# A change to a kernel

A Trainium2 kernel in raw Bass. Each change is traced through the code before it is run; then its result is given, and at the end why.

## The inputs

From the reference program:

~~~python
D_MODEL = 1024
BATCH = 1
SEQ = 512
DEPTH = 2
HEAD_DIM = 64
SWA_HEADS = 6
SWA_WIDTH = SWA_HEADS * HEAD_DIM
DILATED_BRANCHES = ((128, 1), (512, 4), (2048, 16))
SWA_BLOCK = 128
S5_CHANNELS = 256
S5_GROUP = 16
S5_GROUPS = S5_CHANNELS // S5_GROUP
S5_STATE = 64
S5_DT_MIN = 1e-3
S5_DT_MAX = 1e-1
MLA_HEADS = 6
MLA_NOPE = 64
MLA_ROPE = 32
MLA_QK = MLA_NOPE + MLA_ROPE
MLA_V = 64
MLA_WIDTH = MLA_HEADS * MLA_V
MLA_Q_LORA = 256
MLA_KV_LORA = 128
ROPE_THETA = 10000.0
ATTN_BLOCK = 128
D_MIX = SWA_WIDTH + S5_CHANNELS + MLA_WIDTH
IN_SPLITS = (SWA_WIDTH, SWA_WIDTH, SWA_WIDTH, S5_CHANNELS, MLA_Q_LORA, MLA_KV_LORA, MLA_ROPE)
IN_COLS = 3 * SWA_WIDTH + S5_CHANNELS + MLA_Q_LORA + MLA_KV_LORA + MLA_ROPE
T5_BUCKETS = 32
T5_MAX_DISTANCE = 2048
PEER_KEYS = 128
PEER_EXPERTS = PEER_KEYS * PEER_KEYS
PEER_HEADS = 8
PEER_TOPK = 16
PEER_DKEY = 256
PEER_BLOCK = 128
EPS = 1e-6
kernel_name = "hybrid_swa_s5_mla_peer_trunk"
~~~

The reference program's inputs, by name, type and shape:

~~~text
x: float32 [1, 512, 1024]
c: float32 [1, 1024]
w_in: float32 [2, 1024, 1824]
w_out: float32 [2, 1024, 1024]
mix_gain: float32 [2, 1024]
norm1_gain: float32 [2, 1024]
norm2_gain: float32 [2, 1024]
w_ada: float32 [2, 1024, 6144]
b_ada: float32 [2, 6144]
rel_bias: float32 [6, 32]
swa_q_gain: float32 [2, 64]
swa_k_gain: float32 [2, 64]
mla_q_lora_gain: float32 [2, 256]
mla_kv_lora_gain: float32 [2, 128]
w_uq: float32 [2, 256, 576]
w_ukv: float32 [2, 128, 768]
mla_q_gain: float32 [2, 96]
mla_k_gain: float32 [2, 96]
s5_a_re: float32 [2, 16, 64]
s5_a_im: float32 [2, 16, 64]
s5_b_re: float32 [2, 16, 64, 16]
s5_b_im: float32 [2, 16, 64, 16]
s5_c_re: float32 [2, 16, 16, 64]
s5_c_im: float32 [2, 16, 16, 64]
s5_d: float32 [2, 256]
s5_log_dt: float32 [2, 16]
w_glu: float32 [2, 256, 256]
b_glu: float32 [2, 256]
peer_wq: float32 [2, 1024, 2048]
peer_subkeys: float32 [2, 8, 2, 128, 128]
peer_u: float32 [2, 16384, 1024]
peer_v: float32 [2, 16384, 1024]
~~~

## The kernel

This version passes the check below. Parts that the changes do not touch are left out, as marked.

~~~python
import itertools
import math
from contextlib import ExitStack
import numpy as np
import concourse.bass as bass
from concourse import mybir
ALU = mybir.AluOpType
ACT = mybir.ActivationFunctionType
AX = mybir.AxisListType
F32 = mybir.dt.float32
I32 = mybir.dt.int32
U32 = mybir.dt.uint32
P = 128
D = 1024
KD = D // P
S = 512
T = S // P
DEPTH = 2
TILES = DEPTH * T
# ... lines 20 to 35 left out
PH = 8
TOPK = 16
SLOTS = PH * TOPK
# ... lines 39 to 41 left out
LARGEST = 4
GUESTS = {4: (5,), 6: (7,)}
HOSTED = [g for j in sorted(GUESTS) for g in GUESTS[j]]
HOST_OF = {g: j for j in GUESTS for g in GUESTS[j]}
OWN = [j for j in range(TILES) if j not in HOSTED]
GROUPS_OF = [(1, 1, 2, 3, 1)] + [(1, 2, 4, 1) if j in GUESTS else (2, 2, 3, 1) for j in range(1, TILES)]
LOT = LARGEST * TOPK
PAIRS = SLOTS // 2
RING = 8
KEPT = 3
FIRST = 4
# ... lines 53 to 70 left out
WIDE = 256
# ... lines 72 to 79 left out
CP_EYE, CP_SEL, CP_COS, CP_SIN, CP_MEANS, CP_LIST = 0, 128, 256, 320, 384, 424
# ... lines 81 to 86 left out
    mult = sum(((dist >= 0) & (dist % dil == 0) & (dist <= window)).astype(np.float32)
               for window, dil in BRANCHES)
# ... lines 89 to 128 left out
            self.due = next(self.work, None)
ADA_IN = {0: ((0, 0), (0, 1), (0, 2), (0, 4), (0, 3)), 1: ((0, 5),), T + 1: ((1, 5),)}
# ... lines 131 to 136 stand in the diff
def lots_before(j):
    return sum(len(g) for g in GROUPS_OF[:j])
def clocks():
    start, phase = [-LEAD], [0]
    for j in range(1, TILES + 1):
        start.append(max(phase[j - 1], start[j - 1] + PERIOD))
        phase.append(max(phase[j - 1] + PAIRS, start[j] + READY) if j < TILES else None)
    return start, phase
LEAD = 58
READY = 58
# ... lines 147 to 153 stand in the diff
FRONT = [START[j] - 8 if len(GUESTS.get(j, ())) == 2 else START[j] for j in range(TILES)]
SHIFT = 4
APACE = 0.86
STAGES = 4
CROWDED = 14
# ... lines 159 to 165 stand in the diff
    i, n = products(j)[p]
    if j not in GUESTS:
        return START[j] + (4 if i == 0 else 6 + i)
    if p == 0:
        return FRONT[j] + 4
    return FRONT[j] + 6.8 + APACE * (p - 1) + (0.9 * max(0, GUESTS[j].index(n)) if i == 0 else 0.9 * (len(GUESTS[j]) - 1))
def spilled():
    return [(i, g) for j in sorted(GUESTS) for i in range(6) for g in GUESTS[j]]
def evacuated():
    return {c: n + 1 for n, c in enumerate(c for j in OWN for c in products(j) if c != (0, j))}
def unfinished():
    return {c: n + 1 for n, c in enumerate(c for j in OWN for c in products(j) if c[1] != (j, *GUESTS.get(j, ()))[-1])}
def fold_at(k):
    return 3 if k in GUESTS else 0
def norm_clock(j):
    if j in HOSTED or j >= TILES:
        return []
    if j not in GUESTS:
        return [(at(j, 1), j)]
    return [(FRONT[j] + 1, j)] + [(FRONT[j] + 3.4 + 3 * n, g) for n, g in enumerate(GUESTS[j])]
def early_lots(j):
    return lots_of(j)[:-1] if j + 1 < TILES else lots_of(j)
def route_clock(j):
    clock, now = [], 0.0
# ... lines 190 to 202 stand in the diff
def ada_rows(j):
    return list(ADA_IN.get(j, ()))
# ... lines 205 to 208 left out
def chunk_order():
    order = []
    for j in range(TILES):
# ... lines 212 to 219 left out
def build(nc, a, out):
    outer = ExitStack()
    with outer:
# ... lines 223 to 239 left out
        HT = place("HT", [P, KD, P])
# ... lines 241 to 255 left out
        CPK = place("CPK", [P, CPW])
# ... lines 257 to 266 left out
        CAR = place("CAR", [P, 2, SJ])
# ... lines 268 to 277 left out
        eye = CPK[:, CP_EYE:CP_EYE + P]
        SEL = CPK[:, CP_SEL:CP_SEL + P]
        ring = [ringbuf[:, b, :] for b in range(RING)]
        ONE = place("ONE", [P, 8])
# ... lines 282 to 297 left out
        HM = place("HM", [P, D], offset=base + 31232)
# ... lines 299 to 334 left out
        STG = nc.alloc_sbuf_tensor_at("STG", [P, 2, WIDE], F32, offset=stage)
        NG = nc.alloc_sbuf_tensor_at("NG", [P, WIDE], F32, offset=stage + 8 * WIDE)
        WF = nc.alloc_sbuf_tensor_at("WF", [P, FIRST, CHUNK], F32, offset=FLOOR + 8192 * (RING - FIRST))
        PS = outer.enter_context(nc.psum_tensor("PS", [P, 8, 512], F32))
# ... lines 339 to 347 left out
        w_in = [sem(f"w_in{b}") for b in range(2 + FIRST)]
# ... lines 349 to 351 left out
        ring_in = [sem(f"ring_in{b}") for b in range(RING)]
        w_done = sem("w_done")
        keep_in, keep_done = sem("keep_in"), sem("keep_done")
        ad_dot, ad_ev, ad_mm, ad_out, ad_gain, modc = (
            sem(s) for s in ("ad_dot", "ad_ev", "ad_mm", "ad_out", "ad_gain", "modc"))
        k_act, k_dve, bw_tp, bw_ev, tab_f, tab = (sem(f"s5_{s}") for s in ("k_act", "k_dve", "bw_tp", "bw_ev", "tab_f", "tab"))
        ahead_in = [sem(f"ahead_in{b}") for b in range(AHEAD_SLOTS)]
        ahead_step, ahead_acc, ahead_mm, ahead_ev, ahead_gain, ng_in, one_set = (
            sem(f"ah_{s}") for s in ("step", "acc", "mm", "ev", "gain", "ng_in", "one_set"))
        rows_mm, g1_ev = sem("rows_mm"), sem("g1_ev")
        ahead_out = [sem(f"ahead_out{b}") for b in range(2)]
        modc_in, mod_in = sem("modc_in"), sem("mod_in")
# ... lines 364 to 374 left out
        lg, lmax, pexp, ptp, pev, omm, at_fin = (sem(f"at_{s}") for s in ("lg", "lmax", "pexp", "ptp", "pev", "omm", "fin"))
        mx_ss, mx_rs, mx_n, mx_tp, mx_ev, wo_res = (sem(f"mx_{s}") for s in ("ss", "rs", "n", "tp", "ev", "res"))
        n2_ss, n2_h, n2_tp, n2_ev = (sem(f"n2_{s}") for s in ("ss", "h", "tp", "ev"))
# ... lines 378 to 389 left out
        first = number[("wi", 1, 0)]
        slot, turn, before, held = [], [], [], {}
# ... lines 392 to 412 left out
        def input_made(eng, j, p):
# ... lines 414 to 416 left out
            else:
                eng.wait_ge(w_done, number[("wi", j, i)] + 1)
# ... lines 419 to 427 left out
        def ada_done(l, r):
            return out_count[ada_number[("ada", l, 4 * r + 3)]]
        def ada_dotted(eng, c):
            if c[2] // 4 < 2:
                eng.wait_ge(w_done, number[c] + 1)
# ... lines 433 to 439 left out
        def sp_program(sp):
            stores = {"xm": 0, "xf": 0}
            def chunk(c):
                kind, j, i = c
                n = number[c]
                if before[n] is not None:
                    sp.wait_ge(w_done, before[n] + 1)
# ... lines 447 to 458 left out
                sp.dma_start(weights(n)[:, 0:w], src).then_inc(w_in[slot[n]], 16)
# ... lines 460 to 489 left out
            def store_f(k):
                sp.wait_ge(x_done, k + 1)
                dst = xend[k] if k < T else out[0, (k - T) * P:(k - T + 1) * P, :]
                sp.dma_start(dst, HM[:, :]).then_inc(xf_out, 16)
# ... lines 494 to 514 left out
            def store_early(i, g):
# ... lines 516 to 519 left out
                sp.dma_start(fronts[HOSTED.index(g)][:, lo:lo + w], ST[:, e % STAGES, 0:w]).then_inc(early_out[e % STAGES], 16)
            def load_early(j):
                n = HOSTED.index(j)
                sp.wait_ge(s_mm, PH * j)
# ... lines 524 to 567 left out
            for j in range(TILES):
# ... lines 569 to 576 left out
                for c in mine:
                    if c == ("wi", T, 2):
# ... lines 579 to 581 left out
                        sp.wait_ge(n2_h, j)
                        for i, r in enumerate((2, 4, 3)):
                            sp.dma_start(ROWS[:, i, :], ahead[AHEAD.index(r)]).then_inc(mod_in, 16)
# ... lines 585 to 615 left out
                for b in range(HEADS + 1):
# ... lines 617 to 626 left out
                    if b >= 2:
                        sp.wait_ge(lmax, 12 * j + b - 1)
                    elif b == 1 or j == 1:
                        sp.wait_ge(lmax, 12 * j)
                    else:
                        sp.wait_ge(lmax, 12 * (j - 1) + 6)
# ... lines 633 to 660 left out
            store_f(TILES - 1)
            sp.wait_ge(xf_out, 16 * TILES)
        def pool_program(pool):
            pool.memset(ONE[:, :], 1.0).then_inc(one_set, 1)
            table = a["p_uv"]
            for n in range(TILES * SLOTS):
                k, s = divmod(n, SLOTS)
                for g, (h0, _) in enumerate(lots_of(k)):
                    if s == TOPK * h0:
                        pool.wait_ge(idx_done, lots_before(k) + g + 1)
# ... lines 671 to 678 stand in the diff
                    out=ring[n % RING], out_offset=None, in_=table,
                    in_offset=bass.IndirectOffsetOnAxis(ap=IDX[:, k % 2, s:s + 1], axis=0)).then_inc(ring_in[n % RING], 16)
        def pe_program(pe):
            def first_columns():
                for i in range(9):
                    if i < 8:
                        n = number[("ada", 0, i)]
                        pe.wait_ge(w_in[slot[n]], turn[n])
# ... lines 687 to 693 left out
                        last.then_inc(w_done, 1)
                    if i >= 1:
                        pe.wait_ge(ad_ev, i)
                        if i >= 3:
                            pe.wait_ge(ad_out, i - 2)
# ... lines 699 to 702 left out
            def ada_dot(c):
                n, m = number[c], ada_number[c]
                pe.wait_ge(w_in[slot[n]], turn[n])
# ... lines 706 to 711 left out
                last.then_inc(w_done, 1)
# ... lines 713 to 716 left out
            def ada_row(c, bank):
# ... lines 718 to 724 left out
                else:
                    last = pe.matmul(PS[:, bank, WIDE:2 * WIDE], SEL, ADP[:, :], start=True, stop=True)
                last.then_inc(ad_mm, 1)
            def reduce_ahead(r):
# ... lines 729 to 731 left out
                pe.wait_ge(ahead_acc, 2 * (r + 1))
                if r == 4:
# ... lines 734 to 747 stand in the diff
                pe.wait_ge(k_dve, 3 * (l + 1))
                for h in range(2):
                    for c in range(2):
                        last = pe.transpose(PS[:, 6 + h, c * P:(c + 1) * P],
                                            BBS[:, c, 4 * h:4 * h + 4, :].rearrange("p j g -> p (j g)"), eye)
                    last.then_inc(bw_tp, 1)
            def tile(j):
                l, t = divmod(j, T)
                kcols = slice(t * P, (t + 1) * P)
                guests = GUESTS.get(j, ())
# ... lines 758 to 769 left out
                if j in OWN:
                    yield FRONT[j] + 2
                    pe.wait_ge(q_ev, PH * j) if j else pe.wait_ge(ad_out, 8)
# ... lines 773 to 775 left out
                    pe.wait_ge(w_in[slot[n]], turn[n])
                    pe.wait_ge(n1_ev, KD * (j + 1))
                    channels(j, 4, 0)
                    yield FRONT[j] + 5
                    channels(j, 4, 1).then_inc(in_mm if guests else w_done, 1)
                    for m, g in enumerate(guests):
# ... lines 782 to 787 left out
                        pe.wait_ge(n1_ev, KD * (g + 1))
                        for h in range(2):
                            last = channels(g, 4 + (1 + m) % 2, h)
                        last.then_inc(w_done if g == guests[-1] else in_mm, 1)
# ... lines 792 to 795 left out
                pe.wait_ge(u_ev, OWN.index(j) + 1) if j in OWN else pe.wait_ge(ut_in, 16 * (HOSTED.index(j) + 1))
                if j >= 2:
                    pe.wait_ge(x_done, j - 1)
                if j >= 1:
                    pe.wait_ge(s_ev, PH * j)
# ... lines 801 to 818 left out
                if j in OWN:
                    for p, (i, m) in enumerate(products(j)):
# ... lines 821 to 824 left out
                        pe.wait_ge(w_in[slot[n]], turn[n])
# ... lines 826 to 830 left out
                        last.then_inc(in_mm if (i, m) in partly else w_done, 1)
# ... lines 832 to 841 left out
                more = beside(j)
# ... lines 843 to 856 left out
                pe.wait_ge(w_in[slot[n]], turn[n])
# ... lines 858 to 866 left out
                last.then_inc(w_done, 1)
# ... lines 868 to 882 left out
                def glu():
                    n = number[("glu", j, 0)]
                    pe.wait_ge(w_in[slot[n]], turn[n])
# ... lines 886 to 891 left out
                    last.then_inc(w_done, 1)
                def side_rows(h):
                    pe.wait_ge(s5_yb, j + 1)
                    pe.transpose(PS[:, 7, 384:512], YB[:, h, :], eye).then_inc(yb_tp, 1)
                width = (t + 1) * P
                def logits(i):
                    m = 12 * j + i
                    if i >= 2:
                        pe.wait_ge(lmax, m - 1)
# ... lines 901 to 914 left out
                def mix(i):
                    m = 12 * j + i
                    pe.wait_ge(pev, m + 1)
                    if i == HEADS:
                        pe.wait_ge(at_fin, 2 * j + 1)
# ... lines 920 to 925 left out
                for i in range(2 * HEADS + 2):
# ... lines 927 to 937 left out
                    if 2 <= i <= len(more) + 1:
                        pe.wait_ge(lmax, 12 * j + min(i, 2 * HEADS))
                        ada_row(more[i - 2], 4 + (i - 1) % 2)
                    if 1 <= i <= len(more):
                        if i >= 2:
                            pe.wait_ge(pev, 12 * j + i - 1)
                        ada_dot(more[i - 1])
# ... lines 945 to 950 left out
                    if i >= 2:
# ... lines 952 to 963 stand in the diff
                    yield at(j, 35 + i)
# ... lines 965 to 967 left out
                    else:
                        n = number[("wo", j, i)]
                        pe.wait_ge(w_in[slot[n]], turn[n])
                        wt, used = weights(n), w_done
                    if i == 0:
# ... lines 973 to 997 stand in the diff
                pe.wait_ge(n2_h, j + 1)
                for k in range(KD):
                    last = pe.transpose(PS[:, 4 + k // 4, k % 4 * P:(k % 4 + 1) * P],
                                        H2[:, j % 2, k * P:(k + 1) * P], eye)
                    if k % 4 == 3:
                        last.then_inc(n2_tp, 1)
                def score(i):
                    m = PH * j + i
# ... lines 1006 to 1028 stand in the diff
                score(PH - 1)
                if j == T - 1:
                    yield at(j, 55)
                    pe.wait_ge(s_ev, PH * (j + 1))
# ... lines 1033 to 1044 left out
            def pair(k, i):
                m = PAIRS * k + i
                n = 2 * m
                if m == 0:
                    pe.wait_ge(ahead_ev, len(AHEAD) - 1)
                    pe.wait_ge(ahead_gain, 1)
# ... lines 1051 to 1064 left out
            def fold_sides(k):
                pe.wait_ge(s_ev, PH * min(k + 2, TILES))
# ... lines 1067 to 1084 left out
        def act_program(act):
            link = Link(act, act_step)
            def first_columns():
                for i in range(9):
                    if i < 8:
                        act.wait_ge(w_done, number[("ada", 0, i)] + 1)
                        if i >= 1:
                            act.wait_ge(ad_mm, i)
                        act.activation(ADP[:, :], PS[:, 4 + 2 * (i % 2), 0:WIDE], ACT.Copy).then_inc(ad_ev, 1)
                    if i >= 1:
                        act.wait_ge(ad_mm, i)
                        r, at_ = divmod(i - 1, 4)
                        act.activation(MODC[:, 0, r, 2 * at_:2 * at_ + 2], PS[:, 5 + 2 * ((i - 1) % 2), 0:4:2],
                                       ACT.Copy).then_inc(ad_out, 1)
                    yield
            def ada_take(c):
# ... lines 1101 to 1103 left out
                act.activation(ADP[:, :], PS[:, 6, WIDE:2 * WIDE], ACT.Copy).then_inc(ad_ev, 1)
            def ada_keep(c, bank):
# ... lines 1106 to 1109 left out
                if r < 2:
                    act.activation(MODC[:, l, r, 2 * at_:2 * at_ + 2], PS[:, bank, WIDE:WIDE + 4:2],
                                   ACT.Copy).then_inc(ad_out, 1)
                elif r < 4:
                    mine = slice(32 * at_, 32 * at_ + 32)
                    act.activation(ROWS[mine, 2 * r - 4, :], PS[mine, bank, WIDE:2 * WIDE], ACT.Copy).then_inc(ad_out, 1)
                else:
                    act.activation(MOD[:, at_ * WIDE:(at_ + 1) * WIDE], PS[:, bank, WIDE:2 * WIDE],
                                   ACT.Copy).then_inc(ad_out, 1)
            def setup(l):
# ... lines 1120 to 1136 left out
                act.activation(CS[:, :, :], CS[:, :, :], ACT.Copy, scale=-1.0, bias=1.0).then_inc(tab, 1)
            def keep_ahead(r):
                if r == 0:
                    act.wait_ge(ahead_gain, 1)
                else:
# ... lines 1142 to 1148 stand in the diff
                act.wait_ge(g_in, lots_before(j) + g + 1)
                h0, h1 = lots_of(j)[g]
                gate = GATE[:, j % 2, TOPK * h0:TOPK * h1]
                act.activation(gate, gate, ACT.Exp).then_inc(g_exp, 1)
            def bw_evac(l):
                for h in range(2):
                    act.wait_ge(bw_tp, 2 * l + h + 1)
                    act.activation(BW[:, :, h, :], PS[:, 6 + h, 0:2 * P], ACT.Copy).then_inc(bw_ev, 1)
            def head(j, step):
                l = j // T
                x = XM[:, j % 2, :] if j in OWN else guest_x(HOST_OF[j])
                if step == 0:
# ... lines 1161 to 1166 left out
                    else:
                        act.wait_ge(xg_in, 16 * (HOSTED.index(j) + 1))
                        act.wait_ge(n1_tp, 2 * j)
                    act.activation(HM[:, :], x, ACT.Square, accum_out=VN[:, 0:1]).then_inc(n1_ss, 1)
                elif step == 1:
                    act.wait_ge(n1_rs, j + 1)
                    act.activation(HM[:, :], x, ACT.Copy, scale=RN[:, 0:1]).then_inc(n1_h, 1)
                elif step == 2:
                    if j in OWN and j:
                        act.wait_ge(w_done, number[("wq", j - 1, 7)] + 1)
# ... lines 1177 to 1184 left out
            def tile(j):
# ... lines 1186 to 1204 left out
                if j in OWN:
# ... lines 1206 to 1214 left out
                    for p, (i, n) in enumerate(products(j)):
# ... lines 1216 to 1233 left out
                        if p == 0:
                            if j >= 2:
                                act.wait_ge(folded, j - 1)
                            act.activation(UT[:, :, :].rearrange("p h n -> p (h n)"), made, ACT.Copy).then_inc(u_ev, 1)
# ... lines 1238 to 1251 left out
                        act.activation(dst, made, ACT.Copy).then_inc(wi_ev, 1)
# ... lines 1253 to 1257 left out
                else:
                    for step, lo in ((8, 768), (11, 0)):
                        yield from owe(at(j, step))
                        yield at(j, step)
                        act.wait_ge(prj_in, 16 * (HOSTED.index(j) + 1))
                        squares(lo)
                    yield from owe(math.inf)
                more = beside(j)
                act.wait_ge(at_rs, j + 1)
                for c, lo, hi in ((12, 768, 1024), (13, 1024, 1152)):
                    act.activation(PRJ[:, lo:hi], PRJ[:, lo:hi], ACT.Copy, scale=RS[:, c:c + 1]).then_inc(cn, 1)
# ... lines 1269 to 1282 left out
                act.wait_ge(w_done, number[("uk", j, 0)] + 1)
                if j == 1:
                    ahead_stored(act)
                act.activation(VM[:, t, :], PS[:, 7, 0:384], ACT.Copy).then_inc(v_ev, 1)
                for bank, lo, w in ((4, 0, 512), (5, 512, 448)):
                    act.activation(SQ[:, lo:lo + w], PS[:, bank, 0:w], ACT.Square).then_inc(sq3, 1)
# ... lines 1289 to 1304 left out
                def gate():
                    act.wait_ge(w_done, number[("glu", j, 0)] + 1)
# ... lines 1307 to 1315 left out
                def evac(i):
# ... lines 1317 to 1320 left out
                    act.activation(PT[:, i % 2, 0:width], PS[:, 6, 0:width], ACT.Copy).then_inc(pev, 1)
                tables = setup(1) if j == T - 1 else None
                for i in range(2 * HEADS + 2):
# ... lines 1324 to 1326 left out
                    if i < 2 * HEADS:
                        act.wait_ge(lmax, 12 * j + i + 1)
# ... lines 1329 to 1345 left out
                for c, lo, hi in ((0, 0, SWA), (1, SWA, SWA + S5C), (2, SWA + S5C, D)):
                    act.wait_ge(at_fin, 2 * j + (1, 1, 2)[c])
                    act.activation(SQ[:, lo:hi], HM[:, lo:hi], ACT.Square, accum_out=V0[:, c:c + 1]).then_inc(mx_ss, 1)
                yield at(j, 33)
                act.wait_ge(mx_rs, j + 1)
                for c, lo, hi in ((0, 0, SWA), (1, SWA, SWA + S5C), (2, SWA + S5C, D)):
                    act.activation(HM[:, lo:hi], HM[:, lo:hi], ACT.Copy, scale=RS[:, c:c + 1]).then_inc(mx_n, 1)
                yield at(j, 34)
# ... lines 1354 to 1364 stand in the diff
                yield at(j, 41)
                if j == 0:
                    keep_ahead(3)
                for b in range(2):
                    act.wait_ge(n2_tp, 2 * j + b + 1)
                    act.activation(HT[:, 4 * b:4 * b + 4, :].rearrange("p k n -> p (k n)"), PS[:, 4 + b, :],
                                   ACT.Copy).then_inc(n2_ev, 1)
                def score_ev(i):
                    act.wait_ge(s_mm, PH * j + i + 1)
                    dst = SC[:, 2 * i:2 * i + 2, :].rearrange("p h n -> p (h n)") if i < LATE else SKT[:, i % 2, :]
# ... lines 1375 to 1393 stand in the diff
                        next(tables, None)
# ... lines 1395 to 1457 left out
            def sides(k):
                act.wait_ge(summed, SLOTS * (k + 1))
                act.activation(SIDES[:, 0, :, :], PS[:, 0:2, :], ACT.Copy).then_inc(sides_lo, 1)
                act.activation(SIDES[:, 1, :, :], PS[:, 2:4, :], ACT.Copy).then_inc(sides_hi, 1)
# ... lines 1462 to 1472 left out
        def dve_program(dve):
# ... lines 1474 to 1486 left out
            def once():
# ... lines 1488 to 1492 left out
                dve.tensor_copy(CBC[:, :, :], ccol[:, 0, :].unsqueeze(2).to_broadcast([P, KD, 32])).then_inc(cbc_in, 1)
# ... lines 1494 to 1501 left out
            def column_scale(l):
                if l == 0:
                    dve.wait_ge(ad_out, ada_done(0, 1))
                else:
                    dve.wait_ge(modc_in, 16 * 2 * KD)
# ... lines 1507 to 1509 left out
            def row_gain(c, bank):
                m, l, at_ = ada_number[c], c[1], c[2] % 4
                mine = slice(32 * at_, 32 * at_ + 32)
                row = ROWS[mine, 1, :]
                dve.wait_ge(gb_in, 64)
                dve.wait_ge(ad_mm, m + 1)
                link(dve.scalar_tensor_tensor(row, PS[mine, bank, WIDE:2 * WIDE], 1.0, row, ALU.add, ALU.mult), ad_gain)
# ... lines 1517 to 1604 left out
            def add_ahead(j, count):
                if j == 0:
                    for _ in range(count):
                        next(ahead_sum, None)
# ... lines 1609 to 1612 left out
            def tile(j):
# ... lines 1614 to 1619 left out
                def rotate(h):
# ... lines 1621 to 1628 left out
                    link(dve.tensor_tensor(z0, z0, tmp, ALU.add))
                    yield
# ... lines 1631 to 1637 stand in the diff
                            jj = 4 * h + q
                            first = CAR[:, part, jj:jj + 1] if t else 0.0
# ... lines 1640 to 1645 stand in the diff
                    if h == 1:
                        dve.wait_ge(y_mm, 2 * j + 1)
# ... lines 1648 to 1654 left out
                    link(dve.tensor_tensor(CAR[:, 1, 4 * h:4 * h + 4], p2[:, :, P - 1], p3[:, :, P - 1], ALU.add), carried)
                add_ahead(j, KD)
# ... lines 1657 to 1669 stand in the diff
                dve.wait_ge(sq_c, 3 * (j + 1))
# ... lines 1671 to 1682 stand in the diff
                dve.wait_ge(sq3, 2 * (j + 1))
                dve.wait_ge(cn, 2 * (j + 1))
                link.mark(dve.tensor_reduce(V0[:, 0:6], SQ[:, 0:384].rearrange("p (h c) -> p h c", c=NOPE), AX.X, ALU.add))
                link.mark(dve.tensor_reduce(V0[:, 6:12], SQ[:, 384:576].rearrange("p (h c) -> p h c", c=ROPE), AX.X, ALU.add))
                link(dve.tensor_reduce(V0[:, 12:18], SQ[:, 576:960].rearrange("p (h c) -> p h c", c=NOPE), AX.X, ALU.add))
# ... lines 1688 to 1693 stand in the diff
                    link.mark(dve.tensor_tensor(R7[:, h0:h1, :],
                                                PS[:, bank, lo:lo + (h1 - h0) * ROPE].rearrange("p (h c) -> p h c", c=ROPE),
                                                RS[:, 6 + h0:6 + h1].unsqueeze(2).to_broadcast([P, h1 - h0, ROPE]), ALU.mult))
                link(dve.tensor_tensor(KC[:, :, 0:NOPE], PS[:, 5, 64:448].rearrange("p (h c) -> p h c", c=NOPE),
                                       RS[:, 12:18].unsqueeze(2).to_broadcast([P, HEADS, NOPE]), ALU.mult))
# ... lines 1699 to 1713 left out
                dve.tensor_copy(KC[:, :, NOPE:QK], KR[:, :, :].to_broadcast([P, HEADS, ROPE])).then_inc(mla_n, 1)
                if j in OWN:
                    dve.wait_ge(w_done, number[("wi", j, 7)] + 1)
# ... lines 1717 to 1722 left out
                if j == 0:
                    dve.wait_ge(ng_in, 64)
                    dve.wait_ge(ahead_mm, 1)
                    dve.scalar_tensor_tensor(STG[:, 0, :], PS[:, 0, 0:WIDE], 1.0, NG[:, :], ALU.add, ALU.mult)\
                        .then_inc(ahead_gain, 1)
# ... lines 1728 to 1730 left out
                def finish(g):
# ... lines 1732 to 1736 left out
                    dve.tensor_tensor(HM[:, y0:y0 + SWA].rearrange("p (h c) -> p h c", c=HD),
                                      PS[:, 7, 0:384].rearrange("p (h c) -> p h c", c=HD),
                                      RDN[:, 6 * g:6 * g + 6].unsqueeze(2).to_broadcast([P, HEADS, HD]),
                                      ALU.mult).then_inc(at_fin, 1)
# ... lines 1741 to 1743 left out
                for i in range(2 * HEADS + 1):
# ... lines 1745 to 1768 left out
                        band = BM[:, b % 2, 0:width]
                    if i >= 2:
# ... lines 1771 to 1784 stand in the diff
                    next(tables, None)
                yield at(j, 33)
# ... lines 1787 to 1792 left out
                add_ahead(j, 11)
                if j == 1:
                    column_scale(1)
                for i in range(4):
                    yield at(j, 36 + i)
                    cols = slice(i * WIDE, (i + 1) * WIDE)
                    if i < KEPT:
                        dve.wait_ge(keep_done, KEPT * j + i + 1)
# ... lines 1801 to 1809 stand in the diff
                    add_ahead(j, (2, 2, 1, 0)[i])
                    if tables:
# ... lines 1812 to 1817 left out
                dve.wait_ge(rows_mm, 2 * (j + 1))
                dve.wait_ge(wo_res, 4 * (j + 1))
# ... lines 1820 to 1828 stand in the diff
                        next(tables, None)
                        yield at(j, 41.5 + i)
                    for _ in tables:
                        pass
                yield from route(j)
# ... lines 1834 to 1837 left out
            def top16(values, tops, places):
                for half in range(2):
                    part = slice(8 * half, 8 * half + 8)
# ... lines 1841 to 1847 left out
            def lot(j, g):
                nonlocal batched
                l = j // T
                h0, h1 = lots_of(j)[g]
                nh, ns = h1 - h0, TOPK * (h1 - h0)
# ... lines 1853 to 1858 left out
                for h in range(h0, h1):
                    o = mine.start + h - h0
                    for side in range(2):
                        yield
                        if side == 0:
                            dve.wait_ge(s_ev, PH * j + h + 1)
# ... lines 1865 to 1898 left out
                eq4 = eq[:, 0:ns, :].rearrange("p (h s) k -> p h s k", h=nh)
                lst = CPK[:, CP_LIST:CP_LIST + TOPK]
                for i in range(2):
                    yield
                    dve.wait_ge(route_step, routed)
                    step(dve.tensor_tensor(eq[:, 0:ns, :], b2f[:, i, 0:ns].unsqueeze(2).to_broadcast([P, ns, TOPK]),
                                           lst.unsqueeze(1).to_broadcast([P, ns, TOPK]), ALU.is_equal))
# ... lines 1906 to 1911 stand in the diff
                step(dve.scalar_tensor_tensor(ex[:, 0, 0:ns], ex[:, 0, 0:ns], float(KEYS), ex[:, 1, 0:ns], ALU.mult, ALU.add))
                dve.wait_ge(route_step, routed)
                dve.tensor_scalar(IDX[:, j % 2, TOPK * h0:TOPK * h1], ex[:, 0, 0:ns], float(l * EXPERTS), None,
                                  ALU.add).then_inc(idx_done, 1)
                dve.wait_ge(g_exp, lots_before(j) + g + 1)
                step(dve.tensor_reduce(SU[:, 0:nh], gate, AX.X, ALU.add))
                dve.wait_ge(route_step, routed)
                step(dve.reciprocal(SU[:, 0:nh], SU[:, 0:nh]))
# ... lines 1920 to 1944 left out
            def pair(k, i):
# ... lines 1946 to 1949 left out
                for q in range(2):
                    n = 2 * m + q
                    dve.wait_ge(ring_in[n % RING], 16 * (n // RING + 1))
# ... lines 1953 to 1959 left out
            def finish(k):
# ... lines 1961 to 1963 left out
                dve.wait_ge(ad_out, ada_done(k // T, 5))
# ... lines 1965 to 2060 left out
~~~

## The check

Each version is built for the chip and then run in the instruction-level simulator with its race detector on. The run must end, and the outputs must be finite and agree with the reference within bounds. A version can fail by a data race, a semaphore race, a deadlock, NaN or inf, wrong values, a read of memory that it has not written, or a refusal by the build. The simulator fills memory that was never written with NaN and refuses most reads of bytes that still belong to an earlier tile. The race detector takes semaphore waits and drains, with what follows from them, as order. Queue order serves between TensorE's matmuls and transposes, except in the row-tile case below; on another engine it does not order a compute instruction's write after an earlier compute instruction's read, whatever the distance. It also counts as data races, when nothing orders them, two engines on one PSUM bank and 32-partition quadrant, reads included; two matmuls from different row tiles of one tiling mode into one bank and quadrant; and two Pool instructions in which different Q7 cores both read or both write the same 16 partitions, the cores being counted from each operand's start partition. A wait on an engine's compute instruction covers its earlier compute instructions. Most reads of SBUF or PSUM bytes last written under another tensor's name are refused, padding included.

## Change 1, to the kernel above

~~~diff
--- before.py
+++ after.py
@@ -131,6 +131,7 @@
 AHEAD = (4, 0, 1, 2, 3)
 AHEAD_CHUNKS = 4 * len(AHEAD)
 AHEAD_SLOTS = 4
+AHEAD_BANKS = (0, 1, 2, 6, 0)
 def lots_of(j):
     ends = list(itertools.accumulate(GROUPS_OF[j]))
     return [(e - n, e) for e, n in zip(ends, GROUPS_OF[j])]
@@ -147,7 +148,8 @@
 PERIOD = 64
 LATE = PH - 1
 ROUTE_AT, ROUTE_TURN, ROUTE_RATES = 44.5, 56.5, (3.2, 2.4)
-HEAD_COSTS, LOT_COSTS = (1.7, 1.7, 3.3), (1.0, 2.2, 3.4)
+HEAD_COSTS = (1.7, 1.7, 3.3)
+LOT_COSTS = {1: (1.0, 2.2, 3.4), 2: (1.0, 2.2, 3.4), 3: (1.0, 2.2, 3.4), 4: (1.2, 2.2, 1.0, 2.2, 1.8)}
 LATE_AT = (1, 3, 5, 8, 10, 12)
 LATE_GATE = 9
 START, PHASE = clocks()
@@ -159,7 +161,11 @@
 def plain_pairs(m):
     return sum(m_ % PAIRS >= CROWDED for m_ in range(m + 1))
 def at(j, step):
-    return START[j] + step + (2 if step >= 4 else 0) + (SHIFT if step >= 12 and j in GUESTS else 0)
+    if j in HOSTED and step >= 7:
+        wider = 1.5 + (SHIFT - 1.5) * min(1.0, (step - 7) / 12)
+    else:
+        wider = SHIFT if j in GUESTS and step >= 12 else 0
+    return START[j] + step + (2 if step >= 4 else 0) + wider
 def products(j):
     return [(i, n) for i in range(8) for n in (j, *GUESTS.get(j, ()))]
 def product_at(j, p):
@@ -190,13 +196,13 @@
     dense = (ROUTE_TURN - ROUTE_AT) * ROUTE_RATES[0]
     for h0, h1 in early_lots(j):
         clock.append([])
-        for cost in HEAD_COSTS * (h1 - h0) + LOT_COSTS:
+        for cost in HEAD_COSTS * (h1 - h0) + LOT_COSTS[h1 - h0]:
             step = ROUTE_AT + now / ROUTE_RATES[0] if now <= dense else ROUTE_TURN + (now - dense) / ROUTE_RATES[1]
             clock[-1].append(at(j, step + 1 if at(j, step) > PHASE[j] + 1 else step))
             now += cost
     return clock
 def gate_clock(j):
-    return [lot[-len(LOT_COSTS)] for lot in route_clock(j)]
+    return [lot[-len(LOT_COSTS[h1 - h0])] for lot, (h0, h1) in zip(route_clock(j), early_lots(j))]
 def gates_after(j):
     clock = list(zip(gate_clock(j), itertools.count()))
     return clock[-1:] if j + 1 == TILES else [c for c in clock[:-1] if c[0] > FRONT[j + 1]] + clock[-1:]
@@ -671,8 +677,8 @@
                 if n == 0:
                     pool.wait_ge(ahead_acc, AHEAD_CHUNKS // 2)
                     pool.wait_ge(bias_stored, 16)
-                if n == RING - FIRST:
-                    pool.wait_ge(w_done, first)
+                if RING - FIRST <= n < RING:
+                    pool.wait_ge(w_done, max(m for m in range(first) if slot[m] == 2 + n - (RING - FIRST)) + 1)
                 if n >= RING:
                     pool.wait_ge(summed, n - RING + 1)
                 pool.indirect_dma_start(
@@ -734,14 +740,18 @@
                     pe.wait_ge(ahead_gain, 1)
                 row = 24 + 4 * AHEAD[r]
                 for q in range(4):
-                    last = pe.matmul(PS[32 * q:32 * q + 32, r % 4, 0:WIDE], ONE[:, 0:1].to_broadcast([P, 32]),
+                    last = pe.matmul(PS[32 * q:32 * q + 32, AHEAD_BANKS[r], 0:WIDE], ONE[:, 0:1].to_broadcast([P, 32]),
                                      ahead_sums(r)[:, q * WIDE:(q + 1) * WIDE], start=True, stop=(AHEAD[r] < 2), skip_group_check=True)
                 if AHEAD[r] >= 2:
                     for q in range(4):
-                        last = pe.matmul(PS[32 * q:32 * q + 32, r % 4, 0:WIDE],
+                        last = pe.matmul(PS[32 * q:32 * q + 32, AHEAD_BANKS[r], 0:WIDE],
                                          eye[0:ADA_ROWS, row + q:row + q + 1].to_broadcast([ADA_ROWS, 32]),
                                          ADB[:, :], start=False, stop=True, skip_group_check=True)
                 last.then_inc(ahead_mm, 1)
+            def spread_row(i, bank):
+                for q in range(4):
+                    last = spread(i, q, PS[:, bank + q // 2, q % 2 * WIDE:(q % 2 + 1) * WIDE])
+                return last
             def spread(i, q, dst):
                 return pe.matmul(dst, eye[:, 32 * q:32 * q + 1].to_broadcast([P, P]), ROWS[:, i, :], start=True, stop=True)
             def setup(l):
@@ -952,12 +962,26 @@
                         mix(i - 2)
                     if i in (3, 4):
                         side_rows(i - 3)
-                yield at(j, 34)
+                yield at(j, 33)
                 for c in more[-2:]:
                     ada_kept(pe, ada_number[c])
+                if j == 0:
+                    pe.wait_ge(ahead_gain, 1)
+                    pe.wait_ge(ahead_ev, 2)
+                    pe.wait_ge(ad_out, ada_done(0, 2))
+                    spread_row(0, 0).then_inc(rows_mm, 1)
+                    pe.wait_ge(ad_gain, 4)
+                    spread_row(1, 2)
+                else:
+                    pe.wait_ge(lmax, 12 * (j + 1))
+                    if l:
+                        pe.wait_ge(mod_in, 48)
+                    spread_row(0, 4).then_inc(rows_mm, 1)
+                yield at(j, 34)
+                pe.wait_ge(at_fin, 2 * (j + 1))
                 pe.wait_ge(mx_n, 3 * (j + 1))
                 for k in range(KD):
-                    last = pe.transpose(PS[:, 4 + k // 4, k % 4 * P:(k % 4 + 1) * P], HM[:, k * P:(k + 1) * P], eye)
+                    last = pe.transpose(PS[:, 6 + k // 4, k % 4 * P:(k % 4 + 1) * P], HM[:, k * P:(k + 1) * P], eye)
                     if k % 4 == 3:
                         last.then_inc(mx_tp, 1)
                 for i in range(4):
@@ -973,25 +997,23 @@
                         pe.wait_ge(bw_ev, 2 * (l + 1))
                         pe.wait_ge(mx_ev, KD * (j + 1))
                         pe.wait_ge(at_fin, 2 * (j + 1))
-                        pe.wait_ge(ad_out, ada_done(0, 2)) if l == 0 else pe.wait_ge(mod_in, 48)
-                        for q in range(4):
-                            last = spread(0, q, PS[:, 4 + q // 2, q % 2 * WIDE:(q % 2 + 1) * WIDE])
-                        last.then_inc(rows_mm, 1)
                     if i >= 2:
                         pe.wait_ge(wo_res, 4 * j + i - 1)
                     for k in range(KD):
                         last = pe.matmul(PS[:, 6 + i % 2, 0:WIDE], HT[:, k, :], wt[:, k * WIDE:(k + 1) * WIDE],
                                          start=(k == 0), stop=(k == KD - 1))
                     last.then_inc(used, 1)
+                    if j and i == 2:
+                        pe.wait_ge(g1_ev, j + 1)
+                        spread_row(1, 4)
+                if j == 0:
+                    pe.wait_ge(g1_ev, 1)
+                    pe.wait_ge(ad_out, ada_done(0, 3))
+                    spread_row(2, 0).then_inc(rows_mm, 1)
                 yield at(j, 40)
                 pe.wait_ge(wo_res, 4 * (j + 1))
-                if j == 0:
-                    pe.wait_ge(ad_gain, 4)
-                    pe.wait_ge(ad_out, ada_done(0, 3))
-                for i in (1, 2):
-                    for q in range(4):
-                        last = spread(i, q, PS[:, 2 + 2 * i + q // 2, q % 2 * WIDE:(q % 2 + 1) * WIDE])
-                last.then_inc(rows_mm, 1)
+                if j:
+                    spread_row(2, 6).then_inc(rows_mm, 1)
                 yield at(j, 41)
                 if j == 0:
                     reduce_ahead(3)
@@ -1006,23 +1028,31 @@
                     pe.wait_ge(q_ev, m + 1)
                     pe.wait_ge(sk_in[m % 2], 16 * (m // 2 + 1))
                     pe.wait_ge(s_ev, m - 1) if i >= 2 else pe.wait_ge(wo_res, 4 * (j + 1))
+                    if m == 0:
+                        pe.wait_ge(ahead_ev, 3)
                     for h in range(2):
                         last = pe.matmul(PS[:, 6 + i % 2, h * P:(h + 1) * P], QP[:, i % 2, h * P:(h + 1) * P],
                                          SKT[:, m % 2, h * P:(h + 1) * P], start=True, stop=True)
                     last.then_inc(s_mm, 1)
                 for i in range(PH):
                     yield at(j, 42 + 1.5 * i)
+                    if j and i >= 1:
+                        score(i - 1)
                     m, n = PH * j + i, number[("wq", j, i)]
                     pe.wait_ge(w_in[slot[n]], turn[n])
                     pe.wait_ge(q_ev, m - 1) if i >= 2 else pe.wait_ge(n2_ev, 2 * (j + 1))
                     for h in range(2):
+                        if h == 1:
+                            yield at(j, 42.75 + 1.5 * i)
                         for k in range(KD):
                             last = pe.matmul(PS[:, 4 + i % 2, h * P:(h + 1) * P],
                                              weights(n)[:, k * WIDE + h * P:k * WIDE + (h + 1) * P], HT[:, k, :],
                                              start=(k == 0), stop=(k == KD - 1))
                     last.then_inc(w_done, 1)
-                    if i >= 1:
+                    if j == 0 and i > 1:
                         score(i - 1)
+                    if j == 0 and i == 0:
+                        score(0)
                     if j == 0 and i == 5:
                         reduce_ahead(4)
                 yield at(j, 42 + 1.5 * PH)
@@ -1142,7 +1172,7 @@
                     act.wait_ge(ahead_mm, r + 1)
                     if r >= 2:
                         act.wait_ge(ahead_out[r % 2], 16 * (r // 2))
-                    act.activation(STG[:, r % 2, :], PS[:, r % 4, 0:WIDE], ACT.Copy).then_inc(ahead_ev, 1)
+                    act.activation(STG[:, r % 2, :], PS[:, AHEAD_BANKS[r], 0:WIDE], ACT.Copy).then_inc(ahead_ev, 1)
                     act.wait_ge(ahead_ev, r)
                 act.dma_start(ahead[r], STG[:, r % 2, :]).then_inc(ahead_out[r % 2], 16)
             def gates(j, g):
@@ -1354,11 +1384,12 @@
                 for k in range(KD):
                     if k % 4 == 0:
                         act.wait_ge(mx_tp, 2 * j + k // 4 + 1)
-                    act.activation(HT[:, k, :], PS[:, 4 + k // 4, k % 4 * P:(k % 4 + 1) * P], ACT.Copy,
+                    act.activation(HT[:, k, :], PS[:, 6 + k // 4, k % 4 * P:(k % 4 + 1) * P], ACT.Copy,
                                    scale=LP[:, LP_MIX + k:LP_MIX + k + 1]).then_inc(mx_ev, 1)
                 yield at(j, 35)
                 act.wait_ge(rows_mm, 2 * j + 1)
-                act.activation(HM[:, :].rearrange("p (b c) -> p b c", b=2), PS[:, 4:6, :], ACT.Copy).then_inc(g1_ev, 1)
+                spread = PS[:, 4:6, :] if j else PS[:, 0:2, :]
+                act.activation(HM[:, :].rearrange("p (b c) -> p b c", b=2), spread, ACT.Copy).then_inc(g1_ev, 1)
                 yield at(j, 39)
                 act.wait_ge(wo_res, 4 * (j + 1))
                 act.activation(SQ[:, :], XM[:, j % 2, :], ACT.Square, accum_out=VN[:, 1:2]).then_inc(n2_ss, 1)
@@ -1375,19 +1406,23 @@
                     act.activation(dst, PS[:, 6 + i % 2, 0:WIDE], ACT.Copy).then_inc(s_ev, 1)
                 due = [(b, g) for g, b in enumerate(gate_clock(j)[:-len(gates_after(j))])]
                 for i in range(PH + 1):
-                    step = at(j, min(42.5 + 1.5 * i, 42 + 1.5 * PH))
+                    step = at(j, min(43 + 1.5 * i, 42 + 1.5 * PH))
                     while due and due[0][0] <= step:
                         b, g = due.pop(0)
                         yield b
                         gates(j, g)
                     yield step
+                    if j and i >= 1:
+                        score_ev(i - 1)
                     if i < PH:
                         act.wait_ge(w_done, number[("wq", j, i)] + 1)
                         if i >= 2:
                             act.wait_ge(s_mm, PH * j + i - 1)
                         act.activation(QP[:, i % 2, :], PS[:, 4 + i % 2, 0:WIDE], ACT.Copy).then_inc(q_ev, 1)
-                    if i >= 1:
+                    if j == 0 and i > 1:
                         score_ev(i - 1)
+                    if j == 0 and i == 0:
+                        score_ev(0)
                     if j == 0 and i == 6:
                         keep_ahead(4)
                     if tables and i % 2:
@@ -1631,7 +1666,7 @@
                     link.mark(dve.tensor_tensor(z1, bi, c, ALU.mult))
                     link(dve.tensor_tensor(tmp, br, s, ALU.mult), rotated)
                     link(dve.tensor_tensor(z1, z1, tmp, ALU.subtract))
-                def scan(h):
+                def scan(h, then):
                     z0, z1, zr, zi = ((ZB[0], ZB[1], ZB[2], ZB[0]), (ZB[5], ZB[6], ZB[1], ZB[5]))[h]
                     for o, z, part in ((zr, z0, 0), (zi, z1, 1)):
                         for q in range(4):
@@ -1640,6 +1675,8 @@
                             done = link.mark(dve.tensor_tensor_scan(
                                 o[:, q, :], MAG[:, l, jj:jj + 1].to_broadcast([P, P]), z[:, q, :], first, ALU.mult, ALU.add))
                         dve.wait_ge(dve_step, done)
+                        if j in HOSTED and part == 0:
+                            yield at(j, then)
                 def products(h):
                     c, s = CS[:, 4 * h:4 * h + 4, :], SN[:, 4 * h:4 * h + 4, :]
                     zr, zi = ((ZB[2], ZB[0]), (ZB[1], ZB[5]))[h]
@@ -1657,13 +1694,14 @@
                 for _ in rotate(0):
                     yield at(j, 8)
                 yield at(j, 9)
-                scan(0)
+                yield from scan(0, 9.6)
                 yield at(j, 10)
                 products(0)
                 yield at(j, 11)
                 add_ahead(j, KD)
                 for _ in rotate(1):
-                    pass
+                    if j in HOSTED:
+                        yield at(j, 11.6)
                 yield at(j, 12)
                 dve.wait_ge(sq_q, j + 1)
                 link(dve.tensor_reduce(V0[:, 0:12], SQ[:, 0:768].rearrange("p (h c) -> p h c", c=HD), AX.X, ALU.add))
@@ -1671,12 +1709,14 @@
                 link(dve.tensor_tensor(V0[:, 0:15], V0[:, 0:15], CPK[:, CP_MEANS:CP_MEANS + 15], ALU.mult))
                 link(dve.tensor_scalar(V0[:, 0:15], V0[:, 0:15], EPS, None, ALU.add))
                 link(rsqrt(V0[:, 0:15], RS[:, 0:15], 15), at_rs)
+                if j in HOSTED:
+                    yield at(j, 12.6)
                 x = PRJ[:, 0:768].rearrange("p (h c) -> p h c", c=HD)
                 dve.tensor_tensor(x, x, RS[:, 0:12].unsqueeze(2).to_broadcast([P, 12, HD]), ALU.mult).then_inc(swa_n, 1)
                 link.mark(dve.tensor_scalar(R7[:, 6, :], PRJ[:, 1152:1184], RS[:, 14:15], None, ALU.mult))
                 more = beside(j)
                 yield at(j, 13)
-                scan(1)
+                yield from scan(1, 13.6)
                 yield at(j, 14)
                 products(1)
                 yield at(j, 16)
@@ -1688,6 +1728,8 @@
                 link(dve.tensor_tensor(V0[:, 0:18], V0[:, 0:18], CPK[:, CP_MEANS + 15:CP_MEANS + 33], ALU.mult))
                 link(dve.tensor_scalar(V0[:, 0:18], V0[:, 0:18], EPS, None, ALU.add))
                 link(rsqrt(V0[:, 0:18], RS[:, 0:18], 18))
+                if j in HOSTED:
+                    yield at(j, 16.6)
                 link.mark(dve.tensor_tensor(QM[:, :, 0:NOPE], PS[:, 4, 0:384].rearrange("p (h c) -> p h c", c=NOPE),
                                             RS[:, 0:6].unsqueeze(2).to_broadcast([P, HEADS, NOPE]), ALU.mult))
                 for bank, lo, h0, h1 in ((4, 384, 0, 4), (5, 0, 4, 6)):
@@ -1771,14 +1813,15 @@
                         dve.wait_ge(ptp, m - 1)
                     dve.tensor_tensor_reduce(PB[:, i % 2, 0:width], PS[:, 4 + i % 2, 0:width], band, 1.0,
                                              HIGHEST, ALU.add, ALU.min, NMX[:, i % 4:i % 4 + 1]).then_inc(lmax, 1)
+                    if 2 <= i <= len(more) + 1 and more[i - 2][2] // 4 == 4:
+                        row_gain(more[i - 2], 4 + (i - 1) % 2)
                     if i == 7:
+                        add_ahead(j, KD // 4)
                         finish(0)
                     if i in LATE_AT:
                         next(late, None)
                     if i < 8:
-                        add_ahead(j, KD // 2)
-                    if 2 <= i <= len(more) + 1 and more[i - 2][2] // 4 == 4:
-                        row_gain(more[i - 2], 4 + (i - 1) % 2)
+                        add_ahead(j, KD // 4 if i == 7 else KD // 2)
                 yield at(j, 32)
                 finish(1)
                 if tables:
@@ -1801,9 +1844,9 @@
                     else:
                         dve.wait_ge(w_done, number[("wo", j, i)] + 1)
                     if i == 0:
-                        dve.wait_ge(g1_ev, j + 1)
                         if j in HOSTED:
                             dve.wait_ge(xm_in, 16 * (j + 1))
+                        dve.wait_ge(g1_ev, j + 1)
                     res = HM[:, cols]
                     link(dve.tensor_tensor(res, PS[:, 6 + i % 2, 0:WIDE], res, ALU.mult))
                     dve.tensor_tensor(XM[:, j % 2, cols], XM[:, j % 2, cols], res, ALU.add).then_inc(wo_res, 1)
@@ -1820,9 +1863,10 @@
                 if j == 1:
                     dve.wait_ge(ahead_mm, len(AHEAD))
                 halves = h2.rearrange("p (b c) -> p b c", b=2)
+                gain, shift = (PS[:, 4:6, :], PS[:, 6:8, :]) if j else (PS[:, 2:4, :], PS[:, 0:2, :])
                 link(dve.scalar_tensor_tensor(halves, XM[:, j % 2, :].rearrange("p (b c) -> p b c", b=2), RN[:, 1:2],
-                                              PS[:, 4:6, :], ALU.mult, ALU.mult))
-                dve.tensor_tensor(halves, halves, PS[:, 6:8, :], ALU.add).then_inc(n2_h, 1)
+                                              gain, ALU.mult, ALU.mult))
+                dve.tensor_tensor(halves, halves, shift, ALU.add).then_inc(n2_h, 1)
                 add_ahead(j, 2 * KD)
                 if tables:
                     for i in range(3):
@@ -1906,6 +1950,8 @@
                     dve.wait_ge(route_step, routed)
                     step(dve.tensor_tensor(eq4, eq4, i4[:, :, i, :].unsqueeze(2).to_broadcast([P, nh, TOPK, TOPK]),
                                            ALU.mult))
+                    if nh == 4:
+                        yield
                     dve.wait_ge(route_step, routed)
                     step(dve.tensor_reduce(ex[:, i, 0:ns], eq[:, 0:ns, :], AX.X, ALU.add))
                 dve.wait_ge(route_step, routed)
~~~

### Trace

1. Hunks in order.
- `AHEAD_BANKS = (0,1,2,6,0)`: the row of r=3 moves from bank 3 to bank 6.
- `LOT_COSTS` becomes a dict by lot size, and `gate_clock` indexes it.
- `at()` shifts hosted tiles 5 and 7.
- Pool waits on `w_done` per ring slot 4..7.
- `spread_row` is new. Tile 0's row spreads use banks 0-3, later tiles banks 4-7, and the mix transposes move to banks 6-7.
- The PE/ACT score order changes, and `wq` gets a yield.
- DVE: `scan` becomes a generator with extra yields, `row_gain` moves ahead of `finish(0)`, `add_ahead` is split at i=7, `xm_in` is waited earlier, the gain/shift banks change, and four-head lots get a yield.

2. Lot costs. `GROUPS_OF` holds sizes 1, 2, 3, 4, and all are keys. A plain lot has one yield ahead of the expert loop (by the old three costs) and one per i, so 3. With `nh == 4` each i adds one, giving 5 costs, which matches. The late lot has one head: `HEAD_COSTS` 3 + 3 = 6 resumptions, equal to the length of `LATE_AT`. The new yield keeps `eq` live across other DVE work; after it `dve.wait_ge(route_step, routed)` still precedes the reduce. The storage of `eq` is left out, so only its ordering is settled.

3. `at()` for hosted tiles. At step 7 it adds 1.5, at step 19 and beyond 4, and it never decreases. Step 54 gives START+60, below the next START at +64. `at()` stays monotone in `step`, and all engines use the same function.

4. Pool. Ring slot 4 lies on WF index 0, by offset `FLOOR + 8192*(RING-FIRST)`. For n=4 the slot is 2, for n=7 it is 5. The wait is for the last chunk below `first` in that slot, plus one. `w_done` is incremented by PE matmuls in number order, and their completion covers the reads of that WF slot. Could a later chunk use WF? `w_in` has 2+FIRST entries and the formula assumes that slots 2..5 end at `first`, as the old wait also did. The slot table is left out.

5. Tile 0, banks 0-3. PE waits `ahead_gain 1` (DVE read of bank 0) and `ahead_ev 2`. `keep_ahead(0)` makes no `ahead_ev`; r=1 and r=2 make 1 and 2, from banks 1 and 2. Could `keep_ahead(2)` sit after this point and deadlock? ACT from `yield at(j,33)` through `yield at(j,41)` is printed and holds only `keep_ahead(3)`; ACT is past r=2 by then. PE has no `reduce_ahead(2)` in the printed part from 33 to 41 either, so it precedes the wait.

6. Tile 0 rows. `spread_row(0,0)` follows `ada_done(0,2)`, and `spread_row(1,2)` follows `ad_gain 4`. `spread_row(2,0)` overwrites banks 0-1 only after `g1_ev 1`, which is ACT's read of `PS[:, 0:2, :]`, and after `ada_done(0,3)`. `rows_mm` reaches 1, then 2. ACT needs 1 and DVE needs 2. The uncounted second spread precedes the third, and matmuls complete in order. DVE reads gain from 2:4 and shift from 0:2, then gives `n2_h`.

7. Who writes banks 0-3 next? `reduce_ahead(4)` writes bank 0 after PE's `wait_ge(n2_h, 1)`. `pair(0,0)` needs `ahead_ev 4`, which follows that. `reduce_ahead(3)` could otherwise have met DVE's gain read in bank 3, but it now writes bank 6, whose last DVE reader is closed by `wo_res 4`. ACT reads bank 6 after `ahead_mm 4`. `score(0)` overwrites bank 6 after `ahead_ev 3`, which r=3 supplies.

8. Later tiles, banks 4-5. `spread_row(0,4)` waits `lmax 12(j+1)`, the last logits read, and `ada_kept` closes the last two ada chunks. ROWS for layer 1 needs `mod_in 48`, three DMAs of 16. `spread_row(1,4)` at i=2 waits `g1_ev j+1`, which ACT gives after its read of 4:6. ACT reaches it using only `mx_tp` and `rows_mm 2j+1`, both issued before PE's i=2, so there is no cycle. `spread_row(2,6)` follows `wo_res 4(j+1)`. The n2 transposes into 4-5 and `score(0)` into 6 follow `n2_h j+1`.

9. Mix transposes in 6-7. From tile 1 on, bank 6 was last read by ACT for `pev`, and each `mix` waits `pev m+1`; in tile 0 that last read is for `ad_ev`. Bank 7 was read by DVE in `finish`; the new `at_fin 2(j+1)` closes that, and `mx_n` closes ACT's earlier work. The first `wo` into bank 6 waits `mx_ev KD(j+1)`, so all eight ACT reads are over. Does the earlier `rows_mm` let ACT's g1 write of HM overtake PE's HM reads? ACT waits `mx_tp 2j+2` at k=4 first, and the second transposes' completion covers the first. The moved wait for `xm_in` comes before the same DVE instructions.

10. Score order, j>=1. PE i=0: wq0. i=1: `score(0)` needs `q_ev` 8j+1, given by ACT at i=0, then wq1. ACT i=1: `score_ev(0)`, then QP[1]. i=2: `score(1)` needs 8j+2, then wq2 waits `q_ev` m-1 = 8j+1. ACT rewrites QP[0] after `s_mm` 8j+1. i=3: `score(2)` needs `s_ev` 8j+1, already issued. Last: `score(7)` after the loop, `score_ev(7)` at i=8. No circle arises. SP's order of `sk_in` loads against `wq` chunks is left out.

11. Score order, j=0. i=0: wq0, `score(0)`; ACT copies QP[0], then `score_ev(0)`. i=1: only wq1. i=2: wq2, `score(1)`; ACT waits `s_mm 1`, copies QP[0], then `score_ev(1)`. i=7: `score(6)`, then `score(7)` after the loop. Each head is scored once on each engine.

12. Does an ACT gate come before the scores it depends on? Guest-host lot 0: step 44.5+6.7/3.2 = 46.6, with `score_ev(0)` at 44.5. Plain lot (0,2): 48.7, with `score_ev(1)` at 46. Tile 0 lot (1,2): 50.75, with `score_ev(1)` at 46. In order.

13. DVE yields. In `scan` the `dve_step` wait comes before the yield, so ZB[0] is overwritten by part 1 only after part 0 has finished reading. RS is complete at 12.6 and 16.6, since `link` already preceded unlinked readers there. `row_gain` at i needs `ad_mm` from PE's iteration i, which waits `lmax 12j+i`, given one DVE iteration earlier. `add_ahead` still totals 4 at i=7.

14. The printed lines give order for every moved bank and buffer. The riskiest new access is tile 0's use of banks 0-3, closed by `ahead_ev 2`, `g1_ev 1` and the PE wait on `n2_h`. What remains is in hidden lines: SP's key loads and the storage of `eq`. A pass is expected.

Verdict before the run: it passes the check (chance of passing: 77 in 100).

### Result

The version deadlocked.

~~~text
DeadlockException: Deadlock detected!
simulate(): machine quiescent with 6 timeline(s) still parked — deadlock:
  Core 0: PE waits for ACT, ACT waits for PE.
  Core 0: PE is stuck at I-11917 (EventSemaphore, just before kernel.py:1102): s_ev (Sem232) is 46 and must be >= 48. ACT I-21083 (Activation, kernel.py:1406) would add 1, but ACT is stuck at it; 17 more instructions would add to it.
  Core 0: ACT is stuck at I-21083 (Activation, kernel.py:1406): s_mm (Sem233) is 46 and must be >= 47. PE I-11927 (Matmult, kernel.py:1034) would add 1, but comes 7 instructions after I-11917, where PE is stuck; 17 more instructions would add to it.
  Core 0: SP is stuck at I-764 (DMACopy, kernel.py:465): w_done (Sem135) is 133 and must be >= 134. PE I-11954 (Matmult, kernel.py:1048) would add 1, but comes 32 instructions after I-11917, where PE is stuck; 30 more instructions would add to it.
  Core 0: DVE is stuck at I-30545 (EventSemaphore, just before kernel.py:2012): f_folded (Sem244) is 4 and must be >= 5. PE I-11922 (Matmult, kernel.py:1102) would add 1, but comes 4 instructions after I-11917, where PE is stuck; 3 more instructions would add to it.
  Core 0: PL is stuck at I-3552 (RegisterMove, just before kernel.py:684): v_summed (Sem241) is 642 and must be >= 643. PE I-11944 (Matmult, kernel.py:1089) would add 1, but comes 22 instructions after I-11917, where PE is stuck; 381 more instructions would add to it.
~~~

## Trying a fix

PE wants `s_ev` 48. In `fold_sides(k)`, `PH * min(k + 2, TILES)` gives 48 for k=4: all eight scores of tile 5. The count is 46, and ACT's next `score_ev` needs `s_mm` 47, from `score(6)`, queued behind the fold. By `clocks()`, `PHASE[5]` is `START[5] + 58`. The old `at(5, 54)` put `score(7)` at `PHASE[5] - 2`; the new `wider` term in `at()` puts it at `PHASE[5] + 2`, `score(6)` at +0.5. Since `v_summed` is 642, PE has done one pair of tile 5; likely `fold_at(5)` = 0 puts the fold there. `fold_at` grants 3 only to hosts, whose scores end at +2 already. The repair must delay the fold for hosted tiles likewise; tile 7 has the same slip. Changing `fold_at` keeps the new spacing.

~~~diff
--- before.py
+++ after.py
@@ -183,5 +183,5 @@
     return {c: n + 1 for n, c in enumerate(c for j in OWN for c in products(j) if c[1] != (j, *GUESTS.get(j, ()))[-1])}
 def fold_at(k):
-    return 3 if k in GUESTS else 0
+    return 3 if k in GUESTS or k in HOSTED else 0
 def norm_clock(j):
     if j in HOSTED or j >= TILES:
~~~

Tiles 5 and 7 then fold the preceding tile three pairs into their phase, after `score(7)` and `score_ev(7)` at +2, just as host tiles 4 and 6 already do. The left-out callers likely take `fold_at` on every engine that follows the fold. The new risk is tile 6, whose norm at `FRONT[6] + 1` is `PHASE[5] + 7` and now follows a later `finish(4)`; two steps remain. A fault hidden behind the deadlock is possible, but a pass is more likely. Chance of passing: 77 in 100.

The patched version passed the check.

The pass confirms that delaying the fold ends the deadlock; the patched version was not run on a chip. The patch cures the fault by issue order and gives up the earlier place of the folds for tiles 4 and 6. Tile 7 is covered by the same line; the first run stopped before its fold, so that it would have stuck there too rests on the recount alone. Where `fold_at` is called is left out: the try guessed at it with "likely", and the pass agrees.

## Why change 1 failed

The deciding rule comes from the code and the message: a wait in an in-order queue cannot depend, even through another engine, on work issued behind it. Before the change `at(5, 54)` was 318, so `score(7)` preceded `PHASE[5]` = 320 and the fold found its scores issued. A chip would hang too, and the Trainium skill's page on debugging hangs names unsatisfiable waits as a cause.

The trace in hindsight. Step 3 went wrong. It computed "Step 54 gives START+60, below the next START at +64" and closed on "all engines use the same function". The assumption was that only other `at()` times matter. PE's pairs and folds run from `PHASE`, and `READY = 58` puts `PHASE[5]` at START+58, below 60.

`fold_at` gave its delay only to `GUESTS`, the tiles that already had the 4-unit shift. Beside the printed wait in `fold_sides`, that pointed to hosted tiles needing it too. No step visited either function.

Step 10, "No circle arises", followed the scores alone and left out the pair stream that shares PE's queue. Step 14's expected pass rested on both, and its "What remains is in hidden lines" was false: although the calls of `fold_at` are left out, `fold_at` itself, `clocks()` and the `fold_sides` wait are printed. The counts in steps 2, 11 and 12 hold on recounting.

To carry over. When a change delays one of several instruction streams interleaved on an engine, compare its new issue times with every wait that another stream on that engine makes for its results, directly or through another engine. A special case such as `fold_at` that covers only the previously delayed tiles can show which limit the newly delayed ones must meet.
